# A change to a kernel

A Trainium2 kernel in raw Bass. Each change is traced through the code before it is run; then its result is given, and at the end why.

## The inputs

From the reference program:

~~~python
D_MODEL = 2048
BATCH = 1
SEQ = 512
DEPTH = 1
N_HEADS_A = 8
HEAD_DIM_A = 128
D_A = N_HEADS_A * HEAD_DIM_A
MOBA_BLOCK = 256
MOBA_TOPK = 3
Q_CHUNK = 32
N_BUCKETS = 32
MAX_DISTANCE = 128
N_HEADS_B = 8
QK_DIM_B = 128
V_DIM_B = 128
D_B_QK = N_HEADS_B * QK_DIM_B
D_B = N_HEADS_B * V_DIM_B
RET_CHUNK = 128
ROT_BASE = 10000.0
D_PLE = 256
EPS = 1e-6
SPLIT_SIZES = (D_A, D_A, D_A, D_A, D_B_QK, D_B_QK, D_B, D_B, D_MODEL, D_MODEL)
D_IN = sum(SPLIT_SIZES)
kernel_name = 'hybrid_moba_retention_gated_block'
_drawn_inputs = setup_inputs
def setup_inputs(seed: int = 0) -> dict:
    key = jax.random.key(seed)
    ks = jax.random.split(key, 13)
    f32 = jnp.float32
    nrm = lambda k, shape, s: jax.random.normal(k, shape, f32) * s
    return {
        'x': nrm(ks[0], (BATCH, SEQ, D_MODEL), 1.0),
        'p': nrm(ks[1], (DEPTH, BATCH, SEQ, D_PLE), 1.0),
        'g_mix': 1.0 + nrm(ks[2], (DEPTH, D_MODEL), 0.02),
        'w_in': nrm(ks[3], (DEPTH, D_MODEL, D_IN), D_MODEL ** -0.5),
        'w_a': nrm(ks[4], (DEPTH, D_A, D_MODEL), D_A ** -0.5),
        'w_b': nrm(ks[5], (DEPTH, D_B, D_MODEL), D_B ** -0.5),
        'w_out': nrm(ks[6], (DEPTH, D_MODEL, D_MODEL), D_MODEL ** -0.5),
        'g_ple': 1.0 + nrm(ks[7], (DEPTH, D_MODEL), 0.02),
        'w_ple_gate': nrm(ks[8], (DEPTH, D_MODEL, D_MODEL), D_MODEL ** -0.5),
        'w_ple_proj': nrm(ks[9], (DEPTH, D_PLE, D_MODEL), D_PLE ** -0.5),
        'rel_bias': nrm(ks[10], (N_BUCKETS, N_HEADS_A), 0.5),
        'g_final': 1.0 + nrm(ks[11], (D_MODEL,), 0.02),
    }
def setup_inputs(seed=0):
    import zlib
    import numpy as np
    out = dict(_drawn_inputs(seed))
    spreads = {}
    factors = {'g_mix': 4.705, 'g_ple': 8.0, 'rel_bias': 3.112, 'g_final': 2.905}
    for name, (base, spread) in spreads.items():
        noise = np.random.default_rng([zlib.crc32(name.encode()), seed]).standard_normal(out[name].shape)
        drawn = base * np.exp(spread * noise) if base else spread * noise
        out[name] = __import__('jax').numpy.asarray(drawn.astype(out[name].dtype))
    for name, factor in factors.items():
        out[name] = (out[name] * factor).astype(out[name].dtype)
    return out
~~~

## The kernel

This version passes the check below. Parts that the changes do not touch are left out, as marked.

~~~python
from contextlib import ExitStack
import numpy as np
import concourse.bass as bass
from concourse import mybir
P = 128
S, D = 512, 2048
NH, DH = 8, 128
D_A = NH * DH
D_PLE = 256
EPS = 1e-6
BUCKETS, MAX_DISTANCE = 32, 128
BLOCK = 256
ROT_BASE = 10000.0
CH = 512
KT = D // P
KY = D_A // P
TT = S // P
NC_ = D // CH
RAW = 8
SPLIT = 4
LEAD = SPLIT - 1
GATES = 4 * D_A * 2
REV = 640
MASK = -1.0e30
BIG = 1.0e38
KP = D_PLE // P
HEAD0 = NC_ * KP
MERGE0 = HEAD0 + 2 * NH * KT
MERGE_STEPS = 2 * (KT + KY)
# ... lines 30 to 32 left out
STEPS = LAST0 + 2 * KT
F32, F32R = mybir.dt.float32, mybir.dt.float32r
ACT = mybir.ActivationFunctionType
ALU = mybir.AluOpType
AX = mybir.AxisListType
COPY = ACT.Copy
# ... lines 39 to 59 left out
def hybrid_block(nc, x, p, g_mix, w_in, w_a, w_b, w_out, g_ple, w_ple_gate, w_ple_proj, rel_bias,
                 g_final, c_onehot, c_mask, c_cos, c_sin, c_decay, c_ident, out):
    x2d = x.rearrange("b s d -> (b s) d")
    p2d = p.rearrange("l b s d -> (l b s) d")
    out2d = out.rearrange("b s d -> (b s) d")
# ... lines 65 to 70 left out
    bias_row = nc.dram_tensor("bias_row", [NH, REV], F32)
    bias_rep = nc.dram_tensor("bias_rep", [NH * P * REV + REV], F32)
    ple_kept = nc.dram_tensor("ple_kept", [S, D], F32)
    top = [(nc.sbuf_base + 31) // 32 * 32]
    def at(name, shape, dt, offset):
        return nc.alloc_sbuf_tensor_at(name, shape, dt, offset=offset)
    def place(name, shape, dt=F32):
        offset = top[0]
        top[0] += (4 * int(np.prod(shape[1:])) + 31) // 32 * 32
        assert top[0] <= nc.sbuf_usable_end, (name, top[0])
        return at(name, shape, dt, offset), offset
    hT_hi, hT_at = place("hT_hi", [P, KT, S], F32R)
    hT_lo, _ = place("hT_lo", [P, KT, S], F32R)
    yT_hi, yT_at = place("yT_hi", [P, KT, S], F32R)
    yT_lo, _ = place("yT_lo", [P, KT, S], F32R)
    raw, _ = place("raw", [P, RAW, CH])
    w_hi, _ = place("w_hi", [P, SPLIT, CH], F32R)
    w_lo, _ = place("w_lo", [P, SPLIT, CH], F32R)
    pT_hi, _ = place("pT_hi", [P, 2, S], F32R)
    pT_lo, _ = place("pT_lo", [P, 2, S], F32R)
    ident, _ = place("ident", [P, P])
    ones, _ = place("ones", [P, P])
    gmix_col, _ = place("gmix_col", [P, KT])
    gple_col, _ = place("gple_col", [P, KT])
    eps_col, _ = place("eps_col", [P, 1])
    sq_x, _ = place("sq_x", [P, TT])
    rms_x, _ = place("rms_x", [P, TT])
    inv_x, _ = place("inv_x", [P, TT])
    sq1, _ = place("sq1", [P, TT, NC_])
    sum1, _ = place("sum1", [P, TT])
    rms1, _ = place("rms1", [P, TT])
    inv1, _ = place("inv1", [P, TT])
    half1, _ = place("half1", [P, TT])
    sq2, _ = place("sq2", [P, TT, NC_])
    sum2, _ = place("sum2", [P, TT])
    rms2, _ = place("rms2", [P, TT])
    inv2, _ = place("inv2", [P, TT])
    warm, _ = place("warm", [P, 2])
    k_sum, _ = place("k_sum", [P, 1])
    k_mean, _ = place("k_mean", [P, 1])
    finite, _ = place("finite", [P, 2])
    cap, _ = place("cap", [P, 2])
    neg_max, _ = place("neg_max", [P, TT])
    row_sum, _ = place("row_sum", [P, TT])
    row_inv, _ = place("row_inv", [P, TT])
    region = top[0]
    KIB = 1024
    assert region + 52 * KIB <= nc.sbuf_usable_end
    x_nat = at("x_nat", [P, TT, D], F32, region)
    p_nat = at("p_nat", [P, TT, D_PLE], F32, yT_at)
# ... lines 121 to 143 left out
    sin_sb = at("sin_sb", [P, S], F32, region + 50 * KIB)
    rot_cos = at("rot_cos", [P, S], F32, region + 16 * KIB)
    rot_sin = at("rot_sin", [P, S], F32, region + 18 * KIB)
    o_rms = at("o_rms", [P, S], F32, region + 20 * KIB)
    probs_hi = at("probs_hi", [P, 10 * P], F32R, region + 22 * KIB)
    probs_lo = at("probs_lo", [P, 10 * P], F32R, region + 27 * KIB)
    o_sq = at("o_sq", [P, S], F32, region + 32 * KIB)
    sq_junk = at("sq_junk", [P, D], F32, yT_at + 16 * KIB)
    ple_out = at("ple_out", [P, TT, D], F32, yT_at + 32 * KIB)
    merged = at("merged", [P, KT, S], F32, region)
    g_tanh = at("g_tanh", [P, 4, S], F32, region + 32 * KIB)
    x_res = at("x_res", [P, TT, D], F32, region)
    junk = at("junk", [P, CH], F32, region + 32 * KIB)
    pg_tanh = at("pg_tanh", [P, TT, CH], F32, region + 32 * KIB)
    ple = at("ple", [P, TT, D], F32, hT_at)
    gfin = at("gfin", [P, D], F32, hT_at + 32 * KIB)
    junk2 = at("junk2", [P, CH], F32, hT_at + 40 * KIB)
    with ExitStack() as ctx:
        bank = [ctx.enter_context(nc.psum_tensor(f"bank{i}", [P, CH], F32)) for i in range(8)]
        def sem(name):
            return ctx.enter_context(nc.semaphore(name))
        ident_landed, p_landed, x_landed = sem("ident_landed"), sem("p_landed"), [sem(f"x_landed{t}") for t in range(TT)]
        small_landed, rel_landed = sem("small_landed"), sem("rel_landed")
        sq_done, rms_done, inv_done, scaled = sem("sq_done"), sem("rms_done"), sem("inv_done"), sem("scaled")
        ones_set = sem("ones_set")
        bias_mm, bias_added, bias_stored, bias_spread = sem("bias_mm"), sem("bias_added"), sem("bias_stored"), sem("bias_spread")
        p_turned, p_hi, p_lo = sem("p_turned"), sem("p_hi"), sem("p_lo")
        x_turned, h_hi, h_lo = sem("x_turned"), sem("h_hi"), sem("h_lo")
# ... lines 172 to 181 left out
        biased, max_ready, exp_done = sem("biased"), sem("max_ready"), sem("exp_done")
        inv_ready, probs_ready = sem("inv_ready"), sem("probs_ready")
        p_turn, pT_hi_ready, pT_lo_ready = sem("p_turn"), sem("pT_hi_ready"), sem("pT_lo_ready")
        zs_ready, table_landed, rot_landed = sem("zs_ready"), sem("table_landed"), sem("rot_landed")
        rot_cos_done, rot_sin_done, rotated = sem("rot_cos_done"), sem("rot_sin_done"), sem("rotated")
        pv_done, osq_ready, mean_done, root_ready = sem("pv_done"), sem("osq_ready"), sem("mean_done"), sem("root_ready")
        oinv_ready, gated, y_ready, y_hi, y_lo = sem("oinv_ready"), sem("gated"), sem("y_ready"), sem("y_hi"), sem("y_lo")
        merged_ready, tanh_ready = sem("merged_ready"), sem("tanh_ready")
        m_hi, m_lo = sem("m_hi"), sem("m_lo")
        xres_landed, x1_sq = sem("xres_landed"), sem("x1_sq")
        ple_stored, ple_landed = sem("ple_stored"), sem("ple_landed")
        x1_turned, hp_hi, hp_lo = sem("x1_turned"), sem("hp_hi"), sem("hp_lo")
        sum1_ready, rms1_ready, inv1_ready, half1_ready = sem("sum1_ready"), sem("rms1_ready"), sem("inv1_ready"), sem("half1_ready")
# ... lines 195 to 197 left out
        out_ready, last_ready, out_stored = sem("out_ready"), sem("last_ready"), sem("out_stored")
        block = ctx.enter_context(nc.Block())
        def wait_sums(eng, j, group, last_step):
            if j < 3:
                eng.wait_ge(acc_done, group * 3 + (j + 1))
            else:
                eng.wait_ge(step_done, last_step + 1)
        def wait_last_sums(eng, t):
            if t % 2 == 0:
                eng.wait_ge(acc_done, 3 * (G_GATE + NC_ - 1) + t // 2 + 1)
            else:
                eng.wait_ge(step_done, LAST0 + (t // 2 + 1) * KT)
        G_HEAD = NC_
        G_MERGE = G_HEAD + 2 * NH
        G_OUT = G_MERGE + 4 * NC_
        G_GATE = G_OUT + NC_
        R_HEAD = NC_
        R_MERGE = R_HEAD + 2 * NH
        R_OUT = R_MERGE + 2 * NC_
        R_GATE = R_OUT + NC_
        def score_at(t):
            return P * (t * (t + 1) // 2)
        def decayed_at(t):
            return P * (t * TT - t * (t - 1) // 2)
        @block.sync
        def _(sp):
            sp.dma_start(ident[:, :], c_ident).then_inc(ident_landed, 16)
            sp.dma_start(p_nat[:, :, :], p2d.rearrange("(t p) d -> p t d", p=P)).then_inc(p_landed, 16)
            def vectors():
                with nc.allow_non_contiguous_dma(reason="two [2048] vectors, once"):
                    sp.dma_start(gmix_col[:, :], g_mix.rearrange("l (c p) -> p (l c)", p=P)).then_inc(small_landed, 16)
                    sp.dma_start(gple_col[:, :], g_ple.rearrange("l (c p) -> p (l c)", p=P)).then_inc(small_landed, 16)
                sp.dma_start(rel_sb[:, :], rel_bias).then_inc(rel_landed, 16)
                sp.dma_start(onehot[:, :], c_onehot).then_inc(rel_landed, 16)
                sp.dma_start(mask_row[:, :], c_mask).then_inc(rel_landed, 16)
            def load(step_mod, step, src, waits=True, pairs=False):
                slot = step_mod % RAW
                if waits:
                    sp.wait_ge(lo_ready, step - (RAW - 1))
                dst = raw[:, slot, :].rearrange("p (t c) -> p t c", c=src.shape[-1])
                if pairs:
                    src = src.rearrange("(c two) t n -> two c (t n)", two=2)
                    dst = raw[:, slot, :]
                sp.dma_start(dst, src).then_inc(raw_landed[slot], 16)
            def head_weights(k, family, h):
                cols = W_in[k * P:(k + 1) * P, family * 4 * D_A:(family + 1) * 4 * D_A]
                return cols.rearrange("p (t c) -> p t c", t=4)[:, :, bass.ds(h * DH, DH)]
            def weights(W, k, n):
                return W[k * P:(k + 1) * P, bass.ds(n * CH, CH)].rearrange("p (t c) -> p t c", t=1)
            for n in range(NC_):
                for k in range(KP):
                    load(KP * n + k, KP * n + k, weights(W_pp, k, n), waits=False)
            for t in range(TT):
                sp.dma_start(x_nat[:, t, :], x2d[t * P:(t + 1) * P, :]).then_inc(x_landed[t], 16)
            vectors()
            for k in range(KT):
                load(k, HEAD0 + k, head_weights(k, 0, 0))
            sp.wait_ge(bias_added, 2)
# ... lines 256 to 260 left out
            def bias_table(h):
                first = bias_rep[bass.ds(h * (P * REV) + (P - 1), P * (REV - 1))]
                return first.rearrange("(i r) -> i r", r=REV - 1)[:, 0:S]
# ... lines 264 to 313 left out
                for k in range(KT):
                    load(k, n * KT + (GATE0 + k), weights(W_pg, k, n))
            for half in range(2):
                for k in range(KT):
                    load(k, LAST0 + half * KT + k, weights(W_pg, k, NC_ - 1))
            for t in range(TT):
                own = D - CH if t < TT - 1 else D - 2 * CH
                sp.wait_ge(out_ready, t + 1)
                sp.dma_start(out2d[t * P:(t + 1) * P, 0:own], x_res[:, t, 0:own]).then_inc(out_stored, 16)
                sp.wait_ge(last_ready, t + 1 + (t == TT - 1))
                sp.dma_start(out2d[t * P:(t + 1) * P, own:], x_res[:, t, own:]).then_inc(out_stored, 16)
            sp.wait_ge(out_stored, 2 * 16 * TT)
        @block.tensor
        def _(pe):
            def passes(acc, st_hi, st_lo, mv_hi, mv_lo, first, last):
                pe.matmul(acc, st_hi, mv_hi, start=first, stop=False)
                pe.matmul(acc, st_hi, mv_lo, start=False, stop=False)
                return pe.matmul(acc, st_lo, mv_hi, start=False, stop=last)
            def parts_ready(step):
                pe.wait_ge(hi_ready, step + 1)
                pe.wait_ge(lo_ready, step + 1)
            def transposed_step(step_mod, step, accs, a_hi, a_lo, first, last, free=None):
                slot = step_mod % SPLIT
                parts_ready(step)
                for j in range(4):
                    if first and free is not None:
                        free(j)
                    hi, lo = w_hi[:, slot, j * P:(j + 1) * P], w_lo[:, slot, j * P:(j + 1) * P]
                    mm = passes(accs[j][:, :], hi, lo, a_hi, a_lo, first, last)
                    if last and j < 3:
                        mm.then_inc(acc_done, 1)
                mm.then_inc(step_done, 1)
            def natural_step(step_mod, step, accs, a_hi, a_lo, first, last, free=None, tiles=range(TT)):
                slot = step_mod % SPLIT
                parts_ready(step)
                for t in tiles:
                    if first and free is not None:
                        free(t)
                    mm = passes(accs[t][:, :], a_hi[:, t * P:(t + 1) * P], a_lo[:, t * P:(t + 1) * P],
                                w_hi[:, slot, :], w_lo[:, slot, :], first, last)
                    if last and t != tiles[-1]:
                        mm.then_inc(acc_done, 1)
                mm.then_inc(step_done, 1)
            low, high = bank[0:4], bank[4:8]
            pe.wait_ge(ident_landed, 16)
            pe.wait_ge(p_landed, 16)
            for c in range(KP):
                for t in range(TT):
                    mm = pe.transpose(bank[6 + c][:, t * P:(t + 1) * P], p_nat[:, t, c * P:(c + 1) * P], ident[:, :])
                mm.then_inc(p_turned, 1)
            for n in range(NC_):
                for k in range(KP):
                    if n == 0:
                        pe.wait_ge(p_hi, k + 1)
                        pe.wait_ge(p_lo, k + 1)
                    step = n * KP + k
                    natural_step(step, step, low, pT_hi[:, k, :], pT_lo[:, k, :], k == 0, k == KP - 1,
                                 lambda t: pe.wait_ge(bank_read[t], n) if n else None)
            pe.wait_ge(rel_landed, 48)
            for i in range(2):
                half = slice(i * REV // 2, (i + 1) * REV // 2)
                pe.matmul(bank[4 + i][0:NH, 0:REV // 2], rel_sb[:, :], onehot[:, half],
                          start=True, stop=True).then_inc(bias_mm, 1)
            def turn_x(c):
                if c >= 4:
                    pe.wait_ge(h_lo, c - 3)
                elif c < 2:
                    pe.wait_ge(bias_added, c + 1)
                for t in range(TT):
                    if c == 0:
                        pe.wait_ge(scaled, t + 1)
                    mm = pe.transpose(high[c % 4][:, t * P:(t + 1) * P], x_nat[:, t, c * P:(c + 1) * P], ident[:, :])
                mm.then_inc(x_turned, 1)
            def values_turned(J):
                pe.wait_ge(bank_read[2], J + (R_HEAD + 1))
                for t in range(TT):
                    mm = pe.transpose(high[3][:, t * P:(t + 1) * P], v_sb[:, t * P:(t + 1) * P], ident[:, :])
                mm.then_inc(v_turned, 1)
# ... lines 392 to 431 left out
            def retention(k, J):
# ... lines 433 to 435 left out
                if k == 4:
# ... lines 437 to 440 left out
                    for kt in range(TT - 1):
                        tile = slice(kt * P, (kt + 1) * P)
                        passes(high[kt][:, 0:S - kt * P], k_hi[:, tile], k_lo[:, tile],
                               q_hi[:, kt * P:], q_lo[:, kt * P:], True, True).then_inc(scores_done, 1)
                    pe.matmul(high[3][:, 0:P], k_sb[:, 3 * P:], q_sb[:, 3 * P:], start=True, stop=True
                              ).then_inc(scores_done, 1)
                if k == 9:
# ... lines 448 to 452 left out
                        a = decayed_at(kt)
                        passes(high[0][:, kt * P:], v_hi[:, kt, :], v_lo[:, kt, :],
                               probs_hi[:, a:a + S - kt * P], probs_lo[:, a:a + S - kt * P], kt == 0, False)
                    pe.matmul(high[0][:, (TT - 1) * P:], v_last[:, :], probs[:, decayed_at(TT - 1):], start=False,
                              stop=True).then_inc(pv_done, 1)
                if k == 11:
                    pe.wait_ge(osq_ready, J - NH + 1)
                    pe.matmul(high[1][:, :], ones[:, :], o_sq[:, :], start=True, stop=True).then_inc(mean_done, 1)
            def head_group(G, job):
                def free(j):
                    pe.wait_ge(bank_read[j], G + R_HEAD)
                for k in range(KT):
                    if isinstance(G, int) and G == 0:
                        pe.wait_ge(h_hi, k + 1)
                        pe.wait_ge(h_lo, k + 1)
                    transposed_step(k, G * KT + (HEAD0 + k), low, hT_hi[:, k, :], hT_lo[:, k, :], k == 0, k == KT - 1,
                                         free)
                    job(k)
# ... lines 471 to 478 left out
            def merge_group(n, base, job):
                def free_low(g):
                    return lambda j: pe.wait_ge(bank_read[j], g)
                def free_high(g, always):
                    return lambda j: pe.wait_ge(merge_read[j], g) if always else None
                for k in range(KT):
                    transposed_step(k, base + k, low, hT_hi[:, k, :], hT_lo[:, k, :], k == 0, k == KT - 1,
# ... lines 486 to 507 left out
            def turn_x1(n, i):
                for t in range(TT):
                    pe.wait_ge(bank_read[t], R_OUT + n + 1)
                if n == 0:
                    pe.wait_ge(merge_read[i], 2 * NC_)
                else:
                    pe.wait_ge(hp_lo, n * 4 + (i - 3))
                for t in range(TT):
                    mm = pe.transpose(high[i][:, t * P:(t + 1) * P],
                                      x_res[:, t, n * CH + i * P:n * CH + (i + 1) * P], ident[:, :])
                mm.then_inc(x1_turned, 1)
            def out_chunk(n, job):
                def free(t):
                    pe.wait_ge(bank_read[t], R_OUT + n)
                for k in range(KT):
                    if isinstance(n, int) and n == 0:
                        pe.wait_ge(m_hi, k + 1)
                        pe.wait_ge(m_lo, k + 1)
                    natural_step(k, n * KT + (OUT0 + k), low, hT_hi[:, k, :], hT_lo[:, k, :],
                                      k == 0, k == KT - 1, free)
                    job(k)
# ... lines 529 to 531 left out
            def gate_chunk(n):
                def free(t):
                    pe.wait_ge(bank_read[t], n + R_GATE)
                for k in range(KT):
                    if isinstance(n, int) and n == 0:
                        pe.wait_ge(hp_hi, k + 1)
                        pe.wait_ge(hp_lo, k + 1)
                    natural_step(k, n * KT + (GATE0 + k), low, yT_hi[:, k, :], yT_lo[:, k, :],
                                 k == 0, k == KT - 1, free)
                    if isinstance(n, int) and n == 0 and k in (3, 6, 9, 12):
                        turn_x1(NC_ - 1, (k - 3) // 3)
# ... lines 543 to 560 left out
        def tile_landed(eng, mod, step):
            use = step // RAW * 16 if isinstance(step, int) else (step - mod) * (16 // RAW)
            eng.wait_ge(raw_landed[mod], use + 16)
        def parts_free(eng, step):
            if not (isinstance(step, int) and step < SPLIT):
                eng.wait_ge(step_done, step - (SPLIT - 1))
        def raw_view(tile, pairs):
            return tile.rearrange("p (j c two) -> p j two c", j=4, two=2) if pairs else tile
        def split_view(tile, pairs):
            return tile.rearrange("p (j two c) -> p j two c", j=4, two=2) if pairs else tile
        @block.scalar
        def _(act):
            def split_hi(mod, step, pairs=False):
                if isinstance(step, int) and step >= STEPS:
                    return
                mod = mod % RAW
                tile_landed(act, mod, step)
                parts_free(act, step)
                act.activation(split_view(w_hi[:, mod % SPLIT, :], pairs), raw_view(raw[:, mod, :], pairs), COPY
                               ).then_inc(hi_ready, 1)
            def x_rms(t):
                act.wait_ge(x_landed[t], 16)
                act.activation(sq_junk[:, :], x_nat[:, t, :], ACT.Square, accum_out=sq_x[:, t:t + 1]).then_inc(sq_done, 1)
                act.wait_ge(sq_done, t + 1)
                act.activation(rms_x[:, t:t + 1], sq_x[:, t:t + 1], ACT.Sqrt, bias=eps_col[:, :], scale=1.0 / D
                               ).then_inc(rms_done, 1)
            for c in range(KP):
                act.wait_ge(p_turned, c + 1)
                act.activation(pT_hi[:, c, :], bank[6 + c][:, :], COPY).then_inc(p_hi, 1)
            for k in range(LEAD):
                split_hi(k, k)
            act.wait_ge(ones_set, 2)
            for n in range(NC_):
                for k in range(KP):
                    step = n * KP + k
                    split_hi(step + LEAD, step + LEAD)
                if n == 1:
                    x_rms(1)
                for t in (0, 1):
                    wait_sums(act, t, n, None)
                    act.activation(ple_out[:, t, n * CH:(n + 1) * CH], bank[t][:, :], COPY, scale=0.5
                                   ).then_inc(bank_read[t], 1)
                if n == 0:
                    x_rms(0)
                if n == 1:
                    x_rms(2)
                if n == 2:
                    x_rms(3)
            for n in range(NC_):
                for t in range(TT):
                    act.wait_ge(bank_read[t], n + 1)
                act.dma_start(ple_kept[:, n * CH:(n + 1) * CH].rearrange("(t p) c -> p t c", p=P),
                              ple_out[:, :, n * CH:(n + 1) * CH]).then_inc(ple_stored, 16)
            def h_part(c):
                act.wait_ge(x_turned, c + 1)
                act.wait_ge(small_landed, 32)
                act.activation(hT_hi[:, c, :], bank[4 + c % 4][:, :], COPY, scale=gmix_col[:, c:c + 1]).then_inc(h_hi, 1)
            def part_hi(src, dst):
                act.activation(dst, src, COPY).then_inc(qk_hi, 1)
            def values_hi(J):
                act.wait_ge(v_turned, J + 1)
                act.activation(v_hi[:, :, :].rearrange("p t d -> p (t d)"), bank[7][:, :], COPY).then_inc(v_hi_ready, 1)
# ... lines 623 to 642 left out
            def y_part(k, J):
                if k == 15:
                    act.wait_ge(y_ready, J + 2)
                    act.activation(yT_hi[:, bass.ds(J, 1), :].rearrange("p j s -> p (j s)"), y32[:, :], COPY).then_inc(y_hi, 1)
            def retention(k, J):
# ... lines 648 to 657 left out
                        act.wait_ge(probs_ready, J * TT + (2 * i + 2))
                        cols = slice(decayed_at(2 * i), decayed_at(2 * i + 2))
                        act.activation(probs_hi[:, cols], probs[:, cols], COPY).then_inc(w_hi_ready, 1)
                if k == 10:
                    act.wait_ge(pv_done, J + 1)
                    act.activation(o_sq[:, :], bank[4][:, :], ACT.Square).then_inc(osq_ready, 1)
                if k == 12:
                    act.wait_ge(mean_done, J - (NH - 1))
                    act.activation(o_rms[:, :], bank[5][:, :], ACT.Sqrt, bias=eps_col[:, :]).then_inc(root_ready, 1)
                y_part(k, J)
            def head_group(G, job, pairs, next_pairs):
                first = isinstance(G, int) and G == 0
                for k in range(KT):
                    split_hi(k + LEAD, G * KT + (HEAD0 + k + LEAD), pairs if k + LEAD < KT else next_pairs)
                    job(k)
                wait_sums(act, 0, G + G_HEAD, None)
                if not first:
                    act.wait_ge(scores_done, G * TT)
                act.activation(q_sb[:, :], bank[0][:, :], COPY, scale=float(DH) ** -0.5).then_inc(bank_read[0], 1)
                wait_sums(act, 2, G + G_HEAD, None)
                if not first:
                    act.wait_ge(v_turned, G)
                act.activation(v_sb[:, :], bank[2][:, :], COPY).then_inc(bank_read[2], 1)
                act.wait_ge(bank_read[3], G + (R_HEAD + 1))
                if not first:
                    act.wait_ge(zs_ready, G)
                act.activation(z_tanh[:, :], z_half[:, :], ACT.Tanh).then_inc(tanh_ready, 1)
# ... lines 685 to 716 left out
            def merged_part(c):
                act.wait_ge(merged_ready, c + 1)
                if c == 0:
                    act.wait_ge(step_done, OUT0 - KY)
                act.activation(hT_hi[:, c, :], merged[:, c, :], COPY, scale=0.5).then_inc(m_hi, 1)
            def hp_part(c):
                act.wait_ge(x1_turned, c + 1)
                act.activation(yT_hi[:, c, :], bank[4 + c % 4][:, :], COPY, scale=gple_col[:, c:c + 1]).then_inc(hp_hi, 1)
            def x1_square(n, t):
                act.wait_ge(bank_read[t], R_OUT + n + 1)
                if n or t:
                    act.wait_ge(x1_sq, n * TT + t)
                act.activation(junk[:, :], x_res[:, t, n * CH:(n + 1) * CH], ACT.Square,
                               accum_out=sq1[:, t, n:n + 1]).then_inc(x1_sq, 1)
# ... lines 731 to 749 left out
            def x2_square(t, n):
                if t or not (isinstance(n, int) and n == 0):
                    act.wait_ge(x2_sq, n * TT + t)
                act.wait_ge(x2_ready, n * TT + (t + 1))
                act.activation(junk2[:, :], x_res[:, t, bass.ds(n * CH, CH)], ACT.Square,
                               accum_out=sq2[:, t, bass.ds(n, 1)]).then_inc(x2_sq, 1)
# ... lines 756 to 782 left out
            def last_tanh(t):
                act.wait_ge(x2_ready, last * TT + t - 3)
                wait_last_sums(act, t)
                act.activation(pg_tanh[:, t, :], bank[t][:, :], ACT.Tanh, scale=half1[:, t:t + 1]
                               ).then_inc(bank_read[t], 1)
            def last_root(t):
                act.wait_ge(sum2_ready, t + 1)
                act.activation(rms2[:, t:t + 1], sum2[:, t:t + 1], ACT.Sqrt, bias=eps_col[:, :], scale=1.0 / D
                               ).then_inc(rms2_ready, 1)
            def last_scale(t):
                act.wait_ge(inv2_ready, t + 1)
                act.wait_ge(x2_scaled, last * TT)
                chunks = slice(0, (last if t < TT - 1 else last - 1) * CH)
                act.activation(x_res[:, t, chunks], x_res[:, t, chunks], COPY, scale=inv2[:, t:t + 1]
                               ).then_inc(out_ready, 1)
            for k in range(KT):
                split_hi(k + LEAD, LAST0 + k + LEAD)
                if k in (1, 4, 7, 10):
                    x2_square(k // 3, last - 1)
# ... lines 802 to 824 left out
        def _(dve):
            def split_lo(mod, step, pairs=False):
                if isinstance(step, int) and step >= STEPS:
                    return
                mod = mod % RAW
                tile_landed(dve, mod, step)
                parts_free(dve, step)
                dve.wait_ge(hi_ready, step + 1)
                dve.tensor_tensor(split_view(w_lo[:, mod % SPLIT, :], pairs), raw_view(raw[:, mod, :], pairs),
                                  split_view(w_hi[:, mod % SPLIT, :].bitcast(F32), pairs),
                                  ALU.subtract).then_inc(lo_ready, 1)
            dve.memset(eps_col[:, :], EPS).then_inc(ones_set, 1)
            dve.memset(ones[:, :], 1.0 / P).then_inc(ones_set, 1)
            dve.memset(k_sum[:, :], 0.0).then_inc(y_ready, 1)
            dve.memset(k_mean[:, :], 0.0).then_inc(rotated, 1)
            def x_scale(t):
                dve.wait_ge(rms_done, t + 1)
                dve.reciprocal(inv_x[:, t:t + 1], rms_x[:, t:t + 1]).then_inc(inv_done, 1)
                dve.wait_ge(inv_done, t + 1)
                dve.tensor_scalar(x_nat[:, t, :], x_nat[:, t, :], inv_x[:, t:t + 1], None, ALU.mult).then_inc(scaled, 1)
            for c in range(KP):
                dve.wait_ge(p_hi, c + 1)
                dve.tensor_tensor(pT_lo[:, c, :], bank[6 + c][:, :], pT_hi[:, c, :].bitcast(F32), ALU.subtract
                                  ).then_inc(p_lo, 1)
            for k in range(LEAD):
                split_lo(k, k)
            for n in range(NC_):
                for k in range(KP):
                    split_lo(n * KP + k + LEAD, n * KP + k + LEAD)
                for t in (2, 3):
                    wait_sums(dve, t, n, n * KP + KP - 1)
                    dve.tensor_scalar(ple_out[:, t, n * CH:(n + 1) * CH], bank[t][:, :], 0.5, None, ALU.mult
                                      ).then_inc(bank_read[t], 1)
                if n == 1:
                    x_scale(0)
                if n == 2:
                    x_scale(1)
                    x_scale(2)
                    x_scale(3)
            for i in range(2):
                half = slice(i * REV // 2, (i + 1) * REV // 2)
                dve.wait_ge(bias_mm, i + 1)
                dve.tensor_tensor(bias_vec[:, half], bank[4 + i][0:NH, 0:REV // 2], mask_row[:, half], ALU.add
                                  ).then_inc(bias_added, 1)
            def h_part(c):
                dve.wait_ge(h_hi, c + 1)
                dve.scalar_tensor_tensor(out=hT_lo[:, c, :], in0=bank[4 + c % 4][:, :], scalar=gmix_col[:, c:c + 1],
                                         in1=hT_hi[:, c, :].bitcast(F32), op0=ALU.mult, op1=ALU.subtract
                                         ).then_inc(h_lo, 1)
            def silu(J):
                dve.wait_ge(tanh_ready, J + 1)
                dve.scalar_tensor_tensor(out=z_half[:, :], in0=z_tanh[:, :], scalar=1.0, in1=z_half[:, :],
                                         op0=ALU.add, op1=ALU.mult).then_inc(zs_ready, 1)
            def part_lo(J, i, src, hi, dst):
                dve.wait_ge(qk_hi, J * 2 + (i + 1))
                dve.tensor_tensor(dst, src, hi.bitcast(F32), ALU.subtract).then_inc(qk_lo, 1)
            def values_lo(J):
                dve.wait_ge(v_hi_ready, J + 1)
                dve.tensor_tensor(v_lo[:, :, :].rearrange("p t d -> p (t d)"), bank[7][:, :],
                                  v_hi[:, :, :].rearrange("p t d -> p (t d)").bitcast(F32), ALU.subtract
                                  ).then_inc(v_lo_ready, 1)
                dve.tensor_copy(v_last[:, :], bank[7][:, (TT - 1) * P:]).then_inc(v_lo_ready, 1)
            def y_part(k, J):
                if k == 15:
                    dve.wait_ge(y_hi, J + 1)
                    dve.tensor_tensor(yT_lo[:, bass.ds(J, 1), :].rearrange("p j s -> p (j s)"), y32[:, :],
                                      yT_hi[:, bass.ds(J, 1), :].rearrange("p j s -> p (j s)").bitcast(F32),
                                      ALU.subtract).then_inc(y_lo, 1)
# ... lines 893 to 948 left out
            def retention(k, J):
# ... lines 950 to 958 left out
                for i, src in enumerate((q_sb, k_sb)):
                    if k == i:
                        dve.wait_ge(bank_read[i], J + (R_HEAD + 1))
                        dve.wait_ge(rotated, b * 2 + (i + 1))
                        dve.tensor_tensor(rot_cos[:, :], src[:, :], cos_sb[:, :], ALU.mult).then_inc(rot_cos_done, 1)
                        for lo, hi in ((0, 64), (64, 0)):
                            dve.tensor_tensor(rot_sin[lo:lo + 64, :], src[hi:hi + 64, :], sin_sb[hi:hi + 64, :], ALU.mult
# ... lines 966 to 976 left out
                for i in range(2):
                    if k == 7 + i:
                        dve.wait_ge(w_hi_ready, b * 2 + (i + 1))
                        cols = slice(decayed_at(2 * i), decayed_at(2 * i + 2))
                        dve.tensor_tensor(probs_lo[:, cols], probs[:, cols], probs_hi[:, cols].bitcast(F32), ALU.subtract
                                          ).then_inc(w_lo_ready, 1)
                if k == 13:
                    dve.wait_ge(root_ready, b + 1)
                    dve.reciprocal(o_rms[:, :], o_rms[:, :]).then_inc(oinv_ready, 1)
                    dve.tensor_tensor(y32[:, :], bank[4][:, :], z_half[:, :], ALU.mult).then_inc(gated, 1)
                    dve.wait_ge(oinv_ready, b + 1)
                    dve.wait_ge(gated, b + 1)
                    dve.tensor_tensor(y32[:, :], y32[:, :], o_rms[:, :], ALU.mult).then_inc(y_ready, 1)
                y_part(k, J)
            def head_group(G, job, pairs, next_pairs):
                first = isinstance(G, int) and G == 0
                for k in range(KT):
                    split_lo(k + LEAD, G * KT + (HEAD0 + k + LEAD), pairs if k + LEAD < KT else next_pairs)
                    job(k)
                wait_sums(dve, 1, G + G_HEAD, None)
                if not first:
                    dve.wait_ge(scores_done, G * TT)
                dve.tensor_copy(k_sb[:, :], bank[1][:, :]).then_inc(bank_read[1], 1)
                wait_sums(dve, 3, G + G_HEAD, G * KT + (HEAD0 + KT - 1))
                dve.tensor_scalar(z_half[:, :], bank[3][:, :], 0.5, None, ALU.mult).then_inc(bank_read[3], 1)
            for c in range(4):
                h_part(c)
# ... lines 1004 to 1038 left out
            def merged_part(c):
                dve.wait_ge(m_hi, c + 1)
                dve.scalar_tensor_tensor(out=hT_lo[:, c, :], in0=merged[:, c, :], scalar=0.5,
                                         in1=hT_hi[:, c, :].bitcast(F32), op0=ALU.mult, op1=ALU.subtract
                                         ).then_inc(m_lo, 1)
            def hp_part(c):
                dve.wait_ge(hp_hi, c + 1)
                dve.scalar_tensor_tensor(out=yT_lo[:, c, :], in0=bank[4 + c % 4][:, :], scalar=gple_col[:, c:c + 1],
                                         in1=yT_hi[:, c, :].bitcast(F32), op0=ALU.mult, op1=ALU.subtract
                                         ).then_inc(hp_lo, 1)
# ... lines 1049 to 1066 left out
            def x2_times_g(t, n):
                dve.wait_ge(x2_sq, n * TT + (t + 1))
                chunk = x_res[:, t, bass.ds(n * CH, CH)]
                dve.tensor_tensor(chunk, chunk, gfin[:, bass.ds(n * CH, CH)], ALU.mult).then_inc(x2_scaled, 1)
            def x2(t, n):
                dve.wait_ge(bank_read[t], n + (R_GATE + 1))
                dve.scalar_tensor_tensor(out=pg_tanh[:, t, :], in0=pg_tanh[:, t, :], scalar=1.0,
                                         in1=ple[:, t, bass.ds(n * CH, CH)], op0=ALU.add, op1=ALU.mult
                                         ).then_inc(pg_added, 1)
                dve.wait_ge(pg_added, n * TT + (t + 1))
                chunk = x_res[:, t, bass.ds(n * CH, CH)]
                dve.tensor_tensor(chunk, chunk, pg_tanh[:, t, :], ALU.add).then_inc(x2_ready, 1)
            def gate_chunk(n):
                first = isinstance(n, int) and n == 0
                for k in range(KT):
                    split_lo(k + LEAD, n * KT + (GATE0 + k + LEAD))
                    if first:
# ... lines 1084 to 1088 left out
                        if k == 8:
                            dve.wait_ge(rms1_ready, 1)
                            dve.reciprocal(inv1[:, :], rms1[:, :]).then_inc(inv1_ready, 1)
                            dve.wait_ge(inv1_ready, 1)
                            dve.tensor_scalar(half1[:, :], inv1[:, :], 0.5, None, ALU.mult).then_inc(half1_ready, 1)
                    else:
                        x2_of_chunk(k, n - 1)
            def x2_of_chunk(k, n):
                if k in (0, 3, 6, 9):
                    x2(k // 3, n)
                if k in (2, 5, 8, 11):
                    x2_times_g(k // 3, n)
# ... lines 1101 to 1106 left out
            def last_sum(t):
                dve.wait_ge(x2_sq, last * TT + t + 1)
                dve.tensor_reduce(sum2[:, t:t + 1], sq2[:, t, :], AX.X, ALU.add).then_inc(sum2_ready, 1)
            def last_inv(t):
                dve.wait_ge(rms2_ready, t + 1)
                dve.reciprocal(inv2[:, t:t + 1], rms2[:, t:t + 1]).then_inc(inv2_ready, 1)
            def last_scale(t):
                dve.wait_ge(inv2_ready, t + 1)
                if t == TT - 1:
                    chunk = x_res[:, t, (last - 1) * CH:last * CH]
                    dve.tensor_scalar(chunk, chunk, inv2[:, t:t + 1], None, ALU.mult).then_inc(last_ready, 1)
                dve.scalar_tensor_tensor(out=x_res[:, t, last * CH:], in0=x_res[:, t, last * CH:], scalar=inv2[:, t:t + 1],
                                         in1=gfin[:, last * CH:], op0=ALU.mult, op1=ALU.mult).then_inc(last_ready, 1)
            for k in range(KT):
                split_lo(k + LEAD, LAST0 + k + LEAD)
                x2_of_chunk(k, last - 1)
            for k in range(KT):
                split_lo(k + LEAD, LAST0 + KT + k + LEAD)
                if k in (1, 2):
# ... lines 1126 to 1141 left out
INPUTS = ["x", "p", "g_mix", "w_in", "w_a", "w_b", "w_out", "g_ple", "w_ple_gate", "w_ple_proj", "rel_bias",
          "g_final"]
def kernel(**inputs):
# ... lines 1145 to 1150 left out
    for name, a in given.items():
        arrays[f"in_{name}"] = a
        args[name] = nc.dram_tensor(f"in_{name}", a.shape, mybir.dt.from_np(a.dtype), kind="ExternalInput").ap()
    out = nc.dram_tensor("out", inputs["x"].shape, F32, kind="ExternalOutput").ap()
# ... lines 1155 to 1158 left out
~~~

## The check

Each version is built for the chip and then run in the instruction-level simulator with its race detector on. The run must end, and the outputs must be finite and agree with the reference within bounds. A version can fail by a data race, a semaphore race, a deadlock, NaN or inf, wrong values, a read of memory that it has not written, or a refusal by the build. The simulator fills memory that was never written with NaN and refuses most reads of bytes that still belong to an earlier tile.

## Change 1, to the kernel above

~~~diff
--- before.py
+++ after.py
@@ -89,7 +89,7 @@
     pT_hi, _ = place("pT_hi", [P, 2, S], F32R)
     pT_lo, _ = place("pT_lo", [P, 2, S], F32R)
     ident, _ = place("ident", [P, P])
-    ones, _ = place("ones", [P, P])
+    ones, _ = place("ones", [P, P], F32R)
     gmix_col, _ = place("gmix_col", [P, KT])
     gple_col, _ = place("gple_col", [P, KT])
     eps_col, _ = place("eps_col", [P, 1])
@@ -147,7 +147,9 @@
     o_rms = at("o_rms", [P, S], F32, region + 20 * KIB)
     probs_hi = at("probs_hi", [P, 10 * P], F32R, region + 22 * KIB)
     probs_lo = at("probs_lo", [P, 10 * P], F32R, region + 27 * KIB)
-    o_sq = at("o_sq", [P, S], F32, region + 32 * KIB)
+    o_sq = at("o_sq", [P, S], F32, region + 38 * KIB)
+    osq_hi = at("osq_hi", [P, S], F32R, region + 32 * KIB)
+    osq_lo = at("osq_lo", [P, S], F32R, region + 34 * KIB)
     sq_junk = at("sq_junk", [P, D], F32, yT_at + 16 * KIB)
     ple_out = at("ple_out", [P, TT, D], F32, yT_at + 32 * KIB)
     merged = at("merged", [P, KT, S], F32, region)
@@ -222,7 +224,6 @@
         @block.sync
         def _(sp):
             sp.dma_start(ident[:, :], c_ident).then_inc(ident_landed, 16)
-            sp.dma_start(p_nat[:, :, :], p2d.rearrange("(t p) d -> p t d", p=P)).then_inc(p_landed, 16)
             def vectors():
                 with nc.allow_non_contiguous_dma(reason="two [2048] vectors, once"):
                     sp.dma_start(gmix_col[:, :], g_mix.rearrange("l (c p) -> p (l c)", p=P)).then_inc(small_landed, 16)
@@ -246,6 +247,9 @@
                 return W[k * P:(k + 1) * P, bass.ds(n * CH, CH)].rearrange("p (t c) -> p t c", t=1)
             for n in range(NC_):
                 for k in range(KP):
+                    if n == 0:
+                        sp.dma_start(p_nat[:, :, k * P:(k + 1) * P],
+                                     p2d[:, k * P:(k + 1) * P].rearrange("(t p) d -> p t d", p=P)).then_inc(p_landed, 16)
                     load(KP * n + k, KP * n + k, weights(W_pp, k, n), waits=False)
             for t in range(TT):
                 sp.dma_start(x_nat[:, t, :], x2d[t * P:(t + 1) * P, :]).then_inc(x_landed[t], 16)
@@ -317,11 +321,15 @@
                 for k in range(KT):
                     load(k, LAST0 + half * KT + k, weights(W_pg, k, NC_ - 1))
             for t in range(TT):
-                own = D - CH if t < TT - 1 else D - 2 * CH
-                sp.wait_ge(out_ready, t + 1)
-                sp.dma_start(out2d[t * P:(t + 1) * P, 0:own], x_res[:, t, 0:own]).then_inc(out_stored, 16)
-                sp.wait_ge(last_ready, t + 1 + (t == TT - 1))
-                sp.dma_start(out2d[t * P:(t + 1) * P, own:], x_res[:, t, own:]).then_inc(out_stored, 16)
+                own = D - CH if t < 2 else D - 2 * CH
+                ready = t + 1 if t < 2 else 2 * t
+                for of_act in ((True, False) if t < 2 else (False, True)):
+                    if of_act:
+                        sp.wait_ge(out_ready, t + 1)
+                    else:
+                        sp.wait_ge(last_ready, ready)
+                    part = slice(0, own) if of_act else slice(own, D)
+                    sp.dma_start(out2d[t * P:(t + 1) * P, part], x_res[:, t, part]).then_inc(out_stored, 16)
             sp.wait_ge(out_stored, 2 * 16 * TT)
         @block.tensor
         def _(pe):
@@ -356,8 +364,8 @@
                 mm.then_inc(step_done, 1)
             low, high = bank[0:4], bank[4:8]
             pe.wait_ge(ident_landed, 16)
-            pe.wait_ge(p_landed, 16)
             for c in range(KP):
+                pe.wait_ge(p_landed, 16 * (c + 1))
                 for t in range(TT):
                     mm = pe.transpose(bank[6 + c][:, t * P:(t + 1) * P], p_nat[:, t, c * P:(c + 1) * P], ident[:, :])
                 mm.then_inc(p_turned, 1)
@@ -456,8 +464,9 @@
                     pe.matmul(high[0][:, (TT - 1) * P:], v_last[:, :], probs[:, decayed_at(TT - 1):], start=False,
                               stop=True).then_inc(pv_done, 1)
                 if k == 11:
-                    pe.wait_ge(osq_ready, J - NH + 1)
-                    pe.matmul(high[1][:, :], ones[:, :], o_sq[:, :], start=True, stop=True).then_inc(mean_done, 1)
+                    pe.wait_ge(osq_ready, (J - NH) * 3 + 3)
+                    pe.matmul(high[1][:, :], ones[:, :], osq_hi[:, :], start=True, stop=False)
+                    pe.matmul(high[1][:, :], ones[:, :], osq_lo[:, :], start=False, stop=True).then_inc(mean_done, 1)
             def head_group(G, job):
                 def free(j):
                     pe.wait_ge(bank_read[j], G + R_HEAD)
@@ -585,9 +594,10 @@
                 act.activation(rms_x[:, t:t + 1], sq_x[:, t:t + 1], ACT.Sqrt, bias=eps_col[:, :], scale=1.0 / D
                                ).then_inc(rms_done, 1)
             for c in range(KP):
+                split_hi(c, c)
                 act.wait_ge(p_turned, c + 1)
                 act.activation(pT_hi[:, c, :], bank[6 + c][:, :], COPY).then_inc(p_hi, 1)
-            for k in range(LEAD):
+            for k in range(KP, LEAD):
                 split_hi(k, k)
             act.wait_ge(ones_set, 2)
             for n in range(NC_):
@@ -596,6 +606,8 @@
                     split_hi(step + LEAD, step + LEAD)
                 if n == 1:
                     x_rms(1)
+                if n == 2:
+                    x_rms(3)
                 for t in (0, 1):
                     wait_sums(act, t, n, None)
                     act.activation(ple_out[:, t, n * CH:(n + 1) * CH], bank[t][:, :], COPY, scale=0.5
@@ -604,8 +616,6 @@
                     x_rms(0)
                 if n == 1:
                     x_rms(2)
-                if n == 2:
-                    x_rms(3)
             for n in range(NC_):
                 for t in range(TT):
                     act.wait_ge(bank_read[t], n + 1)
@@ -661,6 +671,7 @@
                 if k == 10:
                     act.wait_ge(pv_done, J + 1)
                     act.activation(o_sq[:, :], bank[4][:, :], ACT.Square).then_inc(osq_ready, 1)
+                    act.activation(osq_hi[:, :], bank[4][:, :], ACT.Square).then_inc(osq_ready, 1)
                 if k == 12:
                     act.wait_ge(mean_done, J - (NH - 1))
                     act.activation(o_rms[:, :], bank[5][:, :], ACT.Sqrt, bias=eps_col[:, :]).then_inc(root_ready, 1)
@@ -792,7 +803,7 @@
             def last_scale(t):
                 act.wait_ge(inv2_ready, t + 1)
                 act.wait_ge(x2_scaled, last * TT)
-                chunks = slice(0, (last if t < TT - 1 else last - 1) * CH)
+                chunks = slice(0, (last if t < 2 else last - 1) * CH)
                 act.activation(x_res[:, t, chunks], x_res[:, t, chunks], COPY, scale=inv2[:, t:t + 1]
                                ).then_inc(out_ready, 1)
             for k in range(KT):
@@ -843,24 +854,23 @@
                 dve.wait_ge(inv_done, t + 1)
                 dve.tensor_scalar(x_nat[:, t, :], x_nat[:, t, :], inv_x[:, t:t + 1], None, ALU.mult).then_inc(scaled, 1)
             for c in range(KP):
+                split_lo(c, c)
                 dve.wait_ge(p_hi, c + 1)
                 dve.tensor_tensor(pT_lo[:, c, :], bank[6 + c][:, :], pT_hi[:, c, :].bitcast(F32), ALU.subtract
                                   ).then_inc(p_lo, 1)
-            for k in range(LEAD):
+            for k in range(KP, LEAD):
                 split_lo(k, k)
             for n in range(NC_):
                 for k in range(KP):
                     split_lo(n * KP + k + LEAD, n * KP + k + LEAD)
+                if n in (1, 2):
+                    x_scale(2 * (n - 1))
                 for t in (2, 3):
                     wait_sums(dve, t, n, n * KP + KP - 1)
                     dve.tensor_scalar(ple_out[:, t, n * CH:(n + 1) * CH], bank[t][:, :], 0.5, None, ALU.mult
                                       ).then_inc(bank_read[t], 1)
-                if n == 1:
-                    x_scale(0)
-                if n == 2:
-                    x_scale(1)
-                    x_scale(2)
-                    x_scale(3)
+                if n in (1, 2):
+                    x_scale(2 * n - 1)
             for i in range(2):
                 half = slice(i * REV // 2, (i + 1) * REV // 2)
                 dve.wait_ge(bias_mm, i + 1)
@@ -980,6 +990,10 @@
                         cols = slice(decayed_at(2 * i), decayed_at(2 * i + 2))
                         dve.tensor_tensor(probs_lo[:, cols], probs[:, cols], probs_hi[:, cols].bitcast(F32), ALU.subtract
                                           ).then_inc(w_lo_ready, 1)
+                if k == 10:
+                    dve.wait_ge(osq_ready, b * 3 + 2)
+                    dve.tensor_tensor(osq_lo[:, :], o_sq[:, :], osq_hi[:, :].bitcast(F32), ALU.subtract
+                                      ).then_inc(osq_ready, 1)
                 if k == 13:
                     dve.wait_ge(root_ready, b + 1)
                     dve.reciprocal(o_rms[:, :], o_rms[:, :]).then_inc(oinv_ready, 1)
@@ -1112,11 +1126,11 @@
                 dve.reciprocal(inv2[:, t:t + 1], rms2[:, t:t + 1]).then_inc(inv2_ready, 1)
             def last_scale(t):
                 dve.wait_ge(inv2_ready, t + 1)
-                if t == TT - 1:
+                dve.scalar_tensor_tensor(out=x_res[:, t, last * CH:], in0=x_res[:, t, last * CH:], scalar=inv2[:, t:t + 1],
+                                         in1=gfin[:, last * CH:], op0=ALU.mult, op1=ALU.mult).then_inc(last_ready, 1)
+                if t >= 2:
                     chunk = x_res[:, t, (last - 1) * CH:last * CH]
                     dve.tensor_scalar(chunk, chunk, inv2[:, t:t + 1], None, ALU.mult).then_inc(last_ready, 1)
-                dve.scalar_tensor_tensor(out=x_res[:, t, last * CH:], in0=x_res[:, t, last * CH:], scalar=inv2[:, t:t + 1],
-                                         in1=gfin[:, last * CH:], op0=ALU.mult, op1=ALU.mult).then_inc(last_ready, 1)
             for k in range(KT):
                 split_lo(k + LEAD, LAST0 + k + LEAD)
                 x2_of_chunk(k, last - 1)
~~~

### Trace

1. The hunks, in order.
 - `ones` becomes F32R.
 - `o_sq` moves from region+32 KiB to region+38 KiB; `osq_hi` (32 KiB) and `osq_lo` (34 KiB) are new.
 - The one `p_nat` load becomes two column halves, both on `p_landed`.
 - The final store changes its split (`own`, `ready`).
 - PE waits `p_landed` per c.
 - The retention mean takes two F32R matmuls.
 - ACT: `split_hi(c, c)` comes ahead of each `pT_hi`, `x_rms(3)` moves earlier, a second Square writes `osq_hi`, and the `last_scale` chunks change.
 - DVE: `split_lo` moves, `x_scale` is redistributed, `osq_lo` is produced, and the `last_scale` order and extent change.

2. `ones`. DVE writes `memset(ones[:, :], 1.0 / P)`, and 1/128 is a power of two, so a reduced-mantissa format holds it exactly. The size is unchanged. Both matmul operands of the mean are now F32R. Any use of `ones` in unprinted attention lines cannot be judged.

3. Addresses. `osq_hi` covers 32 to 34 KiB, the old `o_sq` bytes. `osq_lo` covers 34 to 36, `o_sq` 38 to 40. `probs_lo` ends at 27+5 = 32 KiB; `sin_sb` begins at 50. `g_tanh` spans 32 to 40 KiB and already covered the old `o_sq`. The neighbours in lines 121 to 143 are left out, so their bytes stay unknown.

4. Does `osq_ready` count correctly? Per head, ACT adds two at k=10 and DVE adds one after `wait_ge(osq_ready, b * 3 + 2)`. For b=0, DVE waits 2 and PE waits 3. For b=3, the values are 11 and 12; for b=7, 23 and 24. Could ACT's next increments arrive before DVE's third? ACT waits `pv_done` of the next head, which PE issues only after its k=11 wait for 3b+3. No, the increments cannot mix.

5. Reuse of those buffers. ACT rewrites `o_sq` only after that same `pv_done`, which follows DVE's read. `osq_hi` is rewritten after ACT's `mean_done` wait at k=12. DVE rewrites `osq_lo` after its `root_ready` wait at k=13, which itself follows `mean_done`. Bank 4 is read twice by ACT at k=10, then by DVE at k=13 behind `root_ready`; the accesses never meet. The second matmul, with `start=False`, adds to the columns the first has just written.

6. Can DVE's k=10 wait close a cycle? Its splits through k+3 = 13 are already issued. PE needs splits only up to step 9 for its k=9 job and 11 for k=11. ACT reaches k=10 after its own split 13, which needs ten steps of the group finished, and PE supplies those. No cycle.

7. Startup splits. ACT issues split 0, `pT_hi` 0, split 1, `pT_hi` 1, split 2. DVE mirrors that. `hi_ready` still rises 1, 2, 3, and the first four steps have no `step_done` wait. Raw slot 0 is queued between the two p loads and slot 1 after them; both arrive without any wait on SP.

8. `x_rms` and `x_scale`. ACT order is x_rms 0 (end n=0), 1, 2 (n=1), 3 (n=2), so `sq_done` and `rms_done` go 1 to 4. DVE scales 0 and 1 at n=1, 2 and 3 at n=2. At n=1, `x_scale(0)` needs `rms_done` 1, which ACT gives after banks 0 and 1 of n=0. At n=2, `x_scale(2)` needs 3, given at ACT's n=1. PE's n=2 waits only for `bank_read[t]` of 2, already given by then. All move forward.

9. Final stores, with `last` = 3. DVE gives `last_ready` 1, 2, 4, 6 after tiles 0 to 3; `ready` is 1, 2, 4, 6. ACT scales columns 0:1536 for t<2 and 0:1024 otherwise; `own` is 1536 and 1024. DVE covers 1536: for t<2 and both upper chunks for t≥2. Every column is scaled once and stored once. The chunk-2 `x2_times_g` write by DVE precedes `inv2`, whose semaphore is waited on. The total on `out_stored` remains 128. The order of the calls is in left-out lines.

10. `p_landed`. SP issues, with no wait between, `p_nat[:, :, 0:128]` then_inc(p_landed, 16), a raw load with `waits=False`, then `p_nat[:, :, 128:256]` then_inc(p_landed, 16). PE at c=0 executes `pe.wait_ge(p_landed, 16 * (c + 1))`, that is 16, then transposes `p_nat[:, t, 0:128]`. At c=1 it waits 32.

11. Is 16 reached only by the first DMA? Both DMAs can be in flight together. The Trainium skill (DMA: Bandwidth & Descriptors) states that a DMA's increment is made of separate increments from independently finishing engines, that completion is not FIFO per issuing engine, and that two in-flight DMAs sharing a semaphore can satisfy an intermediate threshold before the first has landed. Here 15 counts from half 0 and 1 from half 1 reach 16 while one engine's share of half 0 is still missing. Issue order on SP does not close this. `ident_landed` is a different semaphore and does not help. The wait for 32 would be a full total, but it comes only at c=1.

12. Does anything else order the halves? No consumer runs between them: SP waits on nothing, and PE's c=0 wait is the only guard. Other printed semaphores contrast: `small_landed` is waited at its full 32, `rel_landed` at its full 48, `x_landed` has one semaphore per tile, and `raw_landed[slot]` is reused only after `lo_ready` shows the earlier load was consumed. Thus `p_landed` at 16 is an intermediate threshold that increments from two unordered DMAs can meet.

13. Weighing. Counts of `osq_ready`, `last_ready` and the scaling chain hold on the printed lines. The new SBUF placements rest partly on unseen lines. The `p_landed` wait is the earliest suspect, at the kernel's start, and its ambiguity exists on every schedule because nothing orders the DMAs. The data read behind it could also be stale, but the ambiguous wait comes first. The forecast is a semaphore race, with some doubt on whether the detector treats same-queue DMAs as ordered.

Verdict before the run: it fails with a semaphore race (chance of passing: 24 in 100).

### Result

The version was refused by the build.

~~~text
AssertionError: memset: ap has dtype dt.float32r, which MEMSET cannot write (the compiler back end fails NEFF generation with NCC_IXCG864, an ISA check); memset a float32 bitcast of the access pattern instead, ap.bitcast(dt.float32), which fills it with the constant's float32 bits (a float32r matmul truncates the low 12 mantissa bits of whatever the tile holds)
  line 1169, in kernel: hybrid_block(nc, out=out, **args)
  line 835, in hybrid_block: @block.vector
  line 848, in _: dve.memset(ones[:, :], 1.0 / P).then_inc(ones_set, 1)
~~~

## Trying a fix

The build refuses `dve.memset(ones[:, :], 1.0 / P)`: MEMSET cannot write dt.float32r. The line itself is old; changing `ones` to `place("ones", [P, P], F32R)` set the fault off. The mean still needs that dtype beside `osq_hi` and `osq_lo`, so the repair belongs at the write: a float32 bitcast, exact since 1/128 has no low mantissa bits. The other printed memsets fill F32 tiles. A second fault is mended too, the one in steps 10 to 12: the increments of the second `p_nat` half are ordered neither after the wait for 16 nor after all the increments it counts. One semaphore per half, as `x_landed` has per tile, keeps the split load and makes each 16 a full total.

~~~diff
--- before.py
+++ after.py
@@ -165,5 +165,5 @@
         def sem(name):
             return ctx.enter_context(nc.semaphore(name))
-        ident_landed, p_landed, x_landed = sem("ident_landed"), sem("p_landed"), [sem(f"x_landed{t}") for t in range(TT)]
+        ident_landed, p_landed, x_landed = sem("ident_landed"), [sem(f"p_landed{k}") for k in range(KP)], [sem(f"x_landed{t}") for t in range(TT)]
         small_landed, rel_landed = sem("small_landed"), sem("rel_landed")
         sq_done, rms_done, inv_done, scaled = sem("sq_done"), sem("rms_done"), sem("inv_done"), sem("scaled")
@@ -250,5 +250,5 @@
                     if n == 0:
                         sp.dma_start(p_nat[:, :, k * P:(k + 1) * P],
-                                     p2d[:, k * P:(k + 1) * P].rearrange("(t p) d -> p t d", p=P)).then_inc(p_landed, 16)
+                                     p2d[:, k * P:(k + 1) * P].rearrange("(t p) d -> p t d", p=P)).then_inc(p_landed[k], 16)
                     load(KP * n + k, KP * n + k, weights(W_pp, k, n), waits=False)
             for t in range(TT):
@@ -366,5 +366,5 @@
             pe.wait_ge(ident_landed, 16)
             for c in range(KP):
-                pe.wait_ge(p_landed, 16 * (c + 1))
+                pe.wait_ge(p_landed[c], 16)
                 for t in range(TT):
                     mm = pe.transpose(bank[6 + c][:, t * P:(t + 1) * P], p_nat[:, t, c * P:(c + 1) * P], ident[:, :])
@@ -846,5 +846,5 @@
                                   ALU.subtract).then_inc(lo_ready, 1)
             dve.memset(eps_col[:, :], EPS).then_inc(ones_set, 1)
-            dve.memset(ones[:, :], 1.0 / P).then_inc(ones_set, 1)
+            dve.memset(ones[:, :].bitcast(F32), 1.0 / P).then_inc(ones_set, 1)
             dve.memset(k_sum[:, :], 0.0).then_inc(y_ready, 1)
             dve.memset(k_mean[:, :], 0.0).then_inc(rotated, 1)
~~~

The memset now writes through a float32 view of the same bytes, and each half of `p_nat` has its own full count of 16. The list adds one semaphore, which has to fit among the 256 on the core, of which some are reserved. What remains open rests on left-out lines: another use of `ones` beside a float32 operand, or a neighbour of `o_sq` at 38 KiB or `osq_lo` at 34 KiB. The printed counts agree, so passing is likely. Chance of passing: 82 in 100.

The patched version passed the check.

The pass confirms that the float32 bitcast lets the build go through, and that the counts and placements then hold in the check; the patched version was not run on a chip. The memset patch cures the fault, and `ones` stays F32R. The `p_landed` hunks give up no overlap, but no run tested them alone, so a race on the shared semaphore is not proven by a run. No other printed memset needs mending.

## Why change 1 failed

An instruction that writes a tile must be able to write the dtype that its access pattern carries, and a memset cannot write float32r. The rule comes from the message. Before the change, the default F32 in `place("ones", [P, P])` kept the same memset line legal. The bitcast changes only the memset's view of the bytes; the matmuls still read `ones` as F32R.

On a chip. The build refuses this version, so no program exists and nothing reaches a chip.

The trace in hindsight. Step 2 went wrong. It set the memset beside the new F32R dtype and tested only whether 1/128 is representable; it assumed that a memset may write a float32r tile. The printed code gave a hint, not the rule: the other memsets shown write F32 tiles, and the F32R tiles shown with their writers are written by activations and tensor operations.

Steps 10 to 12 describe a real weakness: two DMAs in flight on `p_landed` with a wait at 16. The Trainium skill's page on DMA supports it. The patched version removes it with `pe.wait_ge(p_landed[c], 16)`. Whether the detector would have reported it was not tested, since the build stopped first; step 13 ranked it as the earliest suspect and so forecast the wrong failure.

Step 4 holds: the patched version keeps `osq_ready` shared by ACT and DVE, and it passed. The placements that step 3 left open, and the left-out uses of `ones` that step 2 left open, raised nothing in that run either. The word "only" in step 8 is too strong: PE at n=2 also waits in `parts_ready` for the split parts of steps 4 and 5. ACT and DVE issue those parts at n=0 and n=1, so the step's conclusion stands.

To carry over. When a change turns a tile's dtype to float32r, check every instruction that writes the tile, including unchanged ones: a memset needs a float32 bitcast of the access pattern.
